# A change to a kernel

A Trainium2 kernel in raw Bass for eight cores. Each change is traced through the code before it is run; then its result is given, and at the end why.

## The inputs

From the reference program:

~~~python
D_MODEL = 1024
BATCH = 16
SEQ = 4096
DEPTH = 2
DEC_BATCH = 8
DEC_SEQ = 64
PAST_LEN = 4096
D_MIX = D_MODEL
POOL_WIDTH = D_MIX // 2
POOL_GROUPS = 4
POOL_GROUP_DIM = POOL_WIDTH // POOL_GROUPS
POOL_WINDOWS = (2, 4, 8, 16)
POOL_KEEP = max(POOL_WINDOWS) - 1
SGU_WIDTH = D_MIX - POOL_WIDTH
SGU_HEADS = 4
SGU_HEAD_DIM = SGU_WIDTH // SGU_HEADS
SGU_CHUNK = 128
D_IN = POOL_WIDTH + 2 * SGU_WIDTH
D_FF = 4 * D_MODEL
N_MOD = 6
EPS = 1e-6
def setup_inputs(seed: int = 0) -> dict:
    key = jax.random.key(seed)
    ks = jax.random.split(key, 20)
    f32 = jnp.float32
    nrm = lambda k, shape: jax.random.normal(k, shape, f32)
    return {
        "x_prompt": nrm(ks[0], (BATCH, SEQ, D_MODEL)),
        "x_sample": nrm(ks[1], (DEC_BATCH, DEC_SEQ, D_MODEL)),
        "state_pool": nrm(ks[2], (DEPTH, DEC_BATCH, POOL_KEEP, POOL_WIDTH)),
        "c_prompt": nrm(ks[3], (BATCH, D_MODEL)),
        "c_sample": nrm(ks[4], (DEC_BATCH, D_MODEL)),
        "w_ada": nrm(ks[5], (DEPTH, D_MODEL, N_MOD * D_MODEL)) * (0.5 * D_MODEL ** -0.5),
        "b_ada": nrm(ks[6], (DEPTH, N_MOD * D_MODEL)) * 0.02,
        "norm_mix_g": 1.0 + 0.05 * nrm(ks[7], (DEPTH, D_MODEL)),
        "w_in": nrm(ks[8], (DEPTH, D_MODEL, D_IN)) * D_MODEL ** -0.5,
        "w_pool": nrm(ks[9], (DEPTH, POOL_GROUPS, POOL_GROUP_DIM, POOL_GROUP_DIM)) * POOL_GROUP_DIM ** -0.5,
        "pool_scale": 1.0 + 0.1 * nrm(ks[10], (DEPTH, POOL_WIDTH)),
        "v_norm_g": 1.0 + 0.05 * nrm(ks[11], (DEPTH, SGU_WIDTH)),
        "v_norm_b": 0.02 * nrm(ks[12], (DEPTH, SGU_WIDTH)),
        "w_spatial": nrm(ks[13], (DEPTH, SGU_HEADS, SGU_CHUNK, SGU_CHUNK)) * SGU_CHUNK ** -0.5,
        "b_spatial": 1.0 + 0.1 * nrm(ks[14], (DEPTH, SGU_HEADS, SGU_CHUNK)),
        "w_out": nrm(ks[15], (DEPTH, D_MIX, D_MODEL)) * D_MIX ** -0.5,
        "norm_ffn_g": 1.0 + 0.05 * nrm(ks[16], (DEPTH, D_MODEL)),
        "w_ff1": nrm(ks[17], (DEPTH, D_MODEL, D_FF)) * D_MODEL ** -0.5,
        "w_ff2": nrm(ks[18], (DEPTH, D_FF, D_MODEL)) * D_FF ** -0.5,
        "final_norm_g": 1.0 + 0.05 * nrm(ks[19], (D_MODEL,)),
    }
~~~

## The kernel

This version passes the check below. Parts that the changes do not touch are left out, as marked.

~~~python
import numpy as np
from contextlib import ExitStack
import concourse.bass as bass
import concourse.mybir as mybir
from concourse.bass_utils import run_bass_kernel_spmd
F32 = mybir.dt.float32
BF16 = mybir.dt.bfloat16
AF = mybir.ActivationFunctionType
ALU = mybir.AluOpType
NCORES = 8
D = 1024
KD = 8
DEPTH = 2
SEQ = 4096
DEC = 64
NTOK = 2 * SEQ + DEC
TILE = 1024
TILEW = TILE + 64
SUB = 512
EPS = 1e-6
RING = 5
NTI = 8
NTL = NTI * DEPTH
# ... lines 24 to 37 left out
class Sub:
    def __init__(self, ti, s):
        self.s = s
        if s == 2:
            self.c0, self.n, self.xj, self.q, self.b = TILE, DEC, 3, None, 2
            self.sample, self.start, self.end, self.g0 = True, False, True, 2 * SEQ
        else:
            self.q = 2 * ti + s
            t0 = (ti % 4) * TILE + s * SUB
            self.c0, self.n, self.xj, self.b = s * SUB, SUB, self.q % 3, ti // 4
            self.sample, self.start, self.end = False, t0 == 0, t0 + SUB == SEQ
            self.g0 = self.b * SEQ + t0
        self.cn = min(128, self.n)
        self.nch = self.n // self.cn
def subs_of(ti):
    return [Sub(ti, s) for s in range(3 if ti == NTI - 1 else 2)]
def norm_order():
    yield (0, 0, 1)
    for i in range(NTL):
        more = (2,) if i // DEPTH == NTI - 1 else ()
        for s in (1,) + more:
            yield (i, s, 1)
        for s in (0, 1) + more:
            yield (i, s, 2)
        if i % 2 == 0:
            if i > 0:
                yield (i - 1, 1, 0)
            yield (i + 1, 0, 1)
        else:
# ... lines 67 to 78 stand in the diff
    dt_in = lambda n, s: nc.dram_tensor(n, s, F32, kind="ExternalInput").ap()
    dt_out = lambda n, s: nc.dram_tensor(n, s, F32, kind="ExternalOutput").ap()
    x_fm = dt_in("x_fm", [128, KD, NTOK])
    smallp_d = dt_in("smallp", [128, NSMALL])
# ... lines 83 to 87 left out
    statein_d = dt_in("statein", [128, DEPTH * 4 * 16])
    w_ada = dt_in("w_ada", [DEPTH, D, 6 * D])
# ... lines 90 to 95 left out
    vout = dt_out("vout", [DEPTH, DEC, 512])
    with ExitStack() as es:
        sb = lambda n, s, d: es.enter_context(nc.sbuf_tensor(n, s, d))
        sem = lambda n: es.enter_context(nc.semaphore(n))
        xs = [sb("xs%d" % j, [128, KD, SUB], F32) for j in range(3)] + [sb("xs3", [128, KD, DEC], F32)]
# ... lines 101 to 132 left out
        statein = sb("statein_sb", [128, DEPTH, 4, 16], F32)
# ... lines 134 to 138 left out
        bsr = [xs[2][:, l, :] for l in range(DEPTH)]
        bank_full = [sem("bank_full%d" % b) for b in range(NBANK)]
        bank_free = [sem("bank_free%d" % b) for b in range(NBANK)]
        ring_full = [sem("ring_full%d" % j) for j in range(RING)]
        x_in = [[sem("x_in%d%d" % (j, k)) for k in range(KD)] for j in range(4)]
        y_out = [[sem("y_out%d%d" % (j, k)) for k in range(KD)] for j in range(4)]
        small_in, state_in, bs_in = sem("small_in"), sem("state_in"), sem("bs_in")
# ... lines 146 to 160 left out
        FREES = []
        def bank(key):
            G[key] = len(G)
            return G[key] % NBANK, G[key] // NBANK
        def full(key):
            return bank_full[G[key] % NBANK], G[key] // NBANK + 1
        def evicted(key):
            return bank_free[G[key] % NBANK], G[key] // NBANK + 1
        def col(c):
            return smallp[:, c:c + 1]
        def sub_no(i, s):
            return 2 * i + s + (1 if i == NTL - 1 else 0)
        def chunks_before(i, s):
            n = 4 * (2 * i + min(s, 2))
            return n + (1 if i == NTL - 1 else 0)
        def tensor_program(e):
            count = {"block": 0, "f1": 0}
            def block_ready(kk):
                i = count["block"]
# ... lines 180 to 187 stand in the diff
                    e.wait_ge(bank_free[b], nb)
                return b
            def spatial_bias(l):
                b = bank_ready(("bt", l))
                for hh in range(4):
                    ins = e.matmul(ps[b][:, hh * 128:(hh + 1) * 128], ones[:, :], WT[:, l * 4 + hh, :], start=True, stop=True)
                ins.then_inc(bank_full[b], 1)
            def ada_block(l, j):
                blk = block_ready(8)
                b = bank_ready(("ada", l, j))
                for m in range(4):
                    for k in range(KD):
                        ins = e.matmul(ps[b][:, m * 3:m * 3 + 3], blk[:, k, m * 128:(m + 1) * 128], scb[:, k, :],
                                       start=k == 0, stop=k == KD - 1)
                ins.then_inc(bank_full[b], 1)
                block_freed(("ada", l, j))
            def stats(i, sub, which):
                n, no = sub.n, NORM_NO[(i, sub.s, which)]
                b = bank_ready(("st", i, sub.s, which))
                for q in range(2):
                    e.wait_ge(sum_step, 3 * (2 * no + q + 1))
                    ins = e.matmul(ps[b][:, :n], ones[:, :], sums[no % 2][q][:, :n], start=q == 0, stop=q == 1)
                ins.then_inc(bank_full[b], 1)
            def pool_in(i, sub, blk):
                for g in range(4):
                    b = bank_ready(("a", i, sub.s, g))
                    for k in range(KD):
                        ins = e.matmul(ps[b][:, :sub.n], blk[:, k, g * 128:(g + 1) * 128], h[:, k, sub.c0:sub.c0 + sub.n],
                                       start=k == 0, stop=k == KD - 1)
                    ins.then_inc(bank_full[b], 1)
# ... lines 218 to 232 left out
            def spatial(i, sub):
                l, cn = i % DEPTH, sub.cn
                e.wait_ge(n_done, chunks_before(i, sub.s) + sub.nch)
                for hh in range(4):
                    b = bank_ready(("sp", i, sub.s, hh))
                    for c in range(sub.nch):
                        ins = e.matmul(ps[b][:, c * cn:(c + 1) * cn], n_t[0:cn, c, hh * 128:(hh + 1) * 128],
                                       WT[0:cn, l * 4 + hh, 0:cn], start=True, stop=True)
                    ins.then_inc(bank_full[b], 1)
            def pool_map(i, sub):
                l, dd = i % DEPTH, (d_t2 if sub.s == 1 else d_t)
                for g in range(4):
                    b = bank_ready(("ya", i, sub.s, g))
                    e.wait_ge(d_done, 4 * sub_no(i, sub.s) + g + 1)
                    e.matmul(ps[b][:, :sub.n], wpool[:, l * 4 + g, :], dd[:, g, :sub.n], start=True,
                             stop=True).then_inc(bank_full[b], 1)
            def out_proj(i, sub, m, blk):
                if m == 0:
                    e.wait_ge(*evicted(("sp", i, sub.s, 3)))
                    e.wait_ge(yb_done, 4 * (sub_no(i, sub.s) + 1))
                    e.wait_ge(*evicted(("ya", i, sub.s, 3)))
                b = bank_ready(("o", i, sub.s, m))
                c = m % 4 * 128
                for k in range(KD):
                    ins = e.matmul(ps[b][:, :sub.n], blk[:, k, c:c + 128], yab[:, k, sub.c0:sub.c0 + sub.n],
                                   start=k == 0, stop=k == KD - 1)
                ins.then_inc(bank_full[b], 1)
# ... lines 260 to 270 left out
            def ff_down(i, half, sub, m, blk):
                if m == 0:
                    e.wait_ge(hid_done, F1_NO[(i, half, sub.s, 15)] + 1)
                b = bank_ready(("f2", i, half, sub.s, m))
                c = m % 2 * 128
                for fc in range(16):
                    ins = e.matmul(ps[b][:, :sub.n], blk[:, fc, c:c + 128], hid[:, fc, sub.c0:sub.c0 + sub.n],
                                   start=fc == 0, stop=fc == 15)
                ins.then_inc(bank_full[b], 1)
            e.wait_ge(ones_done, 1)
            e.wait_ge(scb_done, 1)
            for j in range(4):
                ada_block(0, j)
                if j == 1:
                    stats(0, Sub(0, 0), 1)
            for i in range(NTL):
                ti, l = divmod(i, DEPTH)
                subs = subs_of(ti)
                A, B, C = subs[0], subs[1], (subs[2] if len(subs) > 2 else None)
                late = l == 0 and ti > 0
                bV = block_ready(8)
                for c in range(4):
# ... lines 293 to 300 stand in the diff
                    e.wait_ge(wt_done, 1)
                    for l1 in range(DEPTH):
                        spatial_bias(l1)
                for c in range(4):
                    gate_v(i, B, bV, c)
                if C:
                    stats(i, C, 1)
                spatial(i, A)
                if i == 0:
                    e.wait_ge(wpool_in, 16)
                pool_map(i, A)
                pool_in(i, B, bA)
                gate_u(i, B, bU)
                if C:
# ... lines 315 to 337 stand in the diff
                        stats(i, A, 2)
                if C:
                    for m in range(8):
                        out_proj(i, C, m, bO[m // 4])
                block_freed(("o", i, subs[-1].s, 3))
                block_freed(("o", i, subs[-1].s, 7))
                f1 = []
                for sub in subs:
                    for fc in range(12):
                        if sub is A and fc % 4 == 0:
                            f1.append(block_ready(8))
                        ff_up(i, 0, sub, fc, f1[fc // 4])
                        if sub is A and fc == 2:
                            stats(i, B, 2)
                        if C and sub is B and fc == 1:
# ... lines 353 to 370 stand in the diff
                        for m in range(mb * 2, mb * 2 + 2):
# ... lines 372 to 378 stand in the diff
                    blk = block_ready(8)
                    for sub in subs:
                        for fc in range(fb * 4, fb * 4 + 4):
# ... lines 382 to 388 stand in the diff
                for sub in subs:
                    for m in range(2):
# ... lines 391 to 402 stand in the diff
                        if l == 0:
# ... lines 404 to 417 stand in the diff
                e.preload_act_table_set(name)
            def square(i, sub, which, k):
                n, no = sub.n, count["sq"]
                count["sq"] += 1
                if k % 4 == 0 and no:
                    e.wait_ge(sum_step, 3 * (no // 4))
                if which == 2:
                    e.wait_ge(*evicted(("o", i, sub.s, k)))
                elif which == 1 and i % DEPTH == 0:
                    e.wait_ge(x_in[sub.xj][k], 16 if sub.sample else 16 * (sub.q // 3 + 1))
                else:
                    e.wait_ge(*evicted(("f2", i - which, 1, sub.s, k)))
                e.activation(out=sf[k % 4][:, :n], in_=xs[sub.xj][:, k, :n], func=AF.Square).then_inc(sq_done, 1)
            def root(i, sub, which):
                no, n = NORM_NO[(i, sub.s, which)], sub.n
                if no >= 2:
                    j, s, w = NORM_AT[no - 2]
                    if w:
                        e.wait_ge(nf_done, 8 * (H_NO[(j, s, w)] + 1))
                    else:
                        e.wait_ge(fin_done, 8 * (fin_no(j, s) + 1))
                key = ("st", i, sub.s, which)
                b, r = G[key] % NBANK, rs[no % 2]
                e.wait_ge(*full(key))
                e.activation(out=r[:, :n], in_=ps[b][:, :n], func=AF.Ln, bias=EPS, scale=1.0 / D).then_inc(bank_free[b], 1)
                e.wait_ge(*evicted(key))
                e.activation(out=r[:, :n], in_=r[:, :n], func=AF.Exp, scale=-0.5).then_inc(rs_inv, 1)
            def affine(i, sub, which, k):
# ... lines 446 to 448 left out
                if k == 0:
# ... lines 450 to 455 left out
                    elif i > 0 and not (sub.sample and i == NTL - 2):
# ... lines 457 to 460 left out
            def pool_in(i, sub, g):
                b = G[("a", i, sub.s, g)] % NBANK
                if g == 0:
                    e.wait_ge(halo_in, sub_no(i, sub.s) + 1)
                e.wait_ge(*full(("a", i, sub.s, g)))
                e.activation(out=a_sub[:, g, 16:16 + sub.n], in_=ps[b][:, :sub.n], func=AF.Identity).then_inc(bank_free[b], 1)
# ... lines 467 to 480 left out
            def gate_root(i, sub):
                no = sub_no(i, sub.s)
                e.wait_ge(mv_done, chunks_before(i, sub.s) + sub.nch)
                e.activation(out=sd[0:sub.cn, 0:sub.nch], in_=mv[0:sub.cn, 0:sub.nch, 1], func=AF.Ln, bias=EPS).then_inc(sd_ln, 1)
                e.wait_ge(sd_ln, no + 1)
                e.activation(out=sd[0:sub.cn, 0:sub.nch], in_=sd[0:sub.cn, 0:sub.nch], func=AF.Exp, scale=-0.5).then_inc(sd_inv, 1)
            def pool_map(i, sub):
                l = i % DEPTH
                for g in range(4):
                    b = G[("ya", i, sub.s, g)] % NBANK
                    e.wait_ge(*full(("ya", i, sub.s, g)))
                    e.activation(out=yab[:, g, sub.c0:sub.c0 + sub.n], in_=ps[b][:, :sub.n], func=AF.Identity,
                                 scale=col(C_PSC + l * 4 + g)).then_inc(bank_free[b], 1)
# ... lines 494 to 507 left out
            for k in range(KD):
                square(0, first, 1, k)
            root(0, first, 1)
            for k in range(KD):
                affine(0, first, 1, k)
            for k in range(KD):
                square(0, Sub(0, 1), 1, k)
            for i in range(NTL):
                ti, l = divmod(i, DEPTH)
                subs = subs_of(ti)
                A, B, C = subs[0], subs[1], (subs[2] if len(subs) > 2 else None)
                late = l == 0 and ti > 0
                if late:
                    table("gelu_and_others")
                    for k in range(4):
                        square(i, B, 1, k)
                    gate_v(i, A, 0)
                    gate_v(i, A, 1)
                    for k in range(4, 8):
                        square(i, B, 1, k)
# ... lines 528 to 530 left out
                    root(i, B, 1)
                    affine(i, B, 1, 0)
                    affine(i, B, 1, 1)
                    gate_root(i, A)
                    for g in range(4):
                        pool_in(i, A, g)
# ... lines 537 to 539 left out
                else:
                    root(i, B, 1)
# ... lines 542 to 553 left out
                    pool_in(i, A, 0)
                    affine(i, B, 1, 6)
                    pool_in(i, A, 1)
                    affine(i, B, 1, 7)
                    gate_root(i, A)
                    pool_in(i, A, 2)
                    pool_in(i, A, 3)
                table("gelu_and_others")
                gate_u(i, A)
                if C:
                    for k in range(KD):
                        square(i, C, 1, k)
# ... lines 566 to 577 stand in the diff
                table("gelu_and_others")
                gate_u(i, B)
                if C:
                    gate_v(i, C, 0)
                    for g in range(4):
                        pool_in(i, C, g)
                    gate_u(i, C)
# ... lines 585 to 596 stand in the diff
                    affine(i, A, 2, k)
                for k in range(KD):
                    square(i, B, 2, k)
                for fc in range(12):
                    ff_relu(i, 0, A, fc)
                    if fc == 2:
                        root(i, B, 2)
                    if 3 <= fc < 11:
                        affine(i, B, 2, fc - 3)
                if C:
                    for k in range(KD):
                        square(i, C, 2, k)
                for fc in range(12):
                    ff_relu(i, 0, B, fc)
                    if C and fc == 1:
                        root(i, C, 2)
# ... lines 613 to 617 left out
                for sub in subs:
                    for fc in range(12, 16):
                        ff_relu(i, 0, sub, fc)
                if late:
                    last = Sub(ti - 1, 1)
                    for k in range(KD):
                        square(i - 1, last, 0, k)
                    root(i - 1, last, 0)
                ahead = l == 1 and ti + 1 < NTI
                nxt = Sub(ti + 1, 0) if ahead else None
                for fb in range(4):
                    for sub in subs:
                        for fc in range(fb * 4, fb * 4 + 4):
                            ff_relu(i, 1, sub, fc)
                            if ahead and fb == 0:
                                square(i + 1, nxt, 1, sub.s * 4 + fc)
                            if ahead and fb == 2 and sub is A and fc == 8:
                                root(i + 1, nxt, 1)
                            if ahead and fb == 3 and sub is B:
# ... lines 637 to 640 left out
                if l == 0:
                    for k in range(KD):
                        square(i + 1, A, 1, k)
                    root(i + 1, A, 1)
                    for k in range(KD):
                        affine(i + 1, A, 1, k)
                    for k in range(KD):
                        square(i + 1, B, 1, k)
                else:
                    for k in range(KD):
# ... lines 651 to 661 stand in the diff
                key = ("ada", l, j)
                b = G[key] % NBANK
                e.wait_ge(*full(key))
                c = C_BADA + l * 48 + j * 4
                e.tensor_tensor(out=mod[:, l, j * 4:j * 4 + 4, :], in0=ps[b][:, 0:12].rearrange("p (j b) -> p j b", b=3),
                                in1=smallp[:, c:c + 4].unsqueeze(2).to_broadcast([128, 4, 3]), op=ALU.add).then_inc(bank_free[b], 1)
            def norm_scale(l, which):
                gm, j0, c = (gm1, 8, C_GMIX + l * 8) if which == 1 else (gm2, 32, C_GFFN + l * 8)
                e.wait_ge(*evicted(("ada", l, j0 // 4)))
                e.wait_ge(*evicted(("ada", l, j0 // 4 + 1)))
                e.scalar_tensor_tensor(out=gm[:, l, :, :], in0=mod[:, l, j0:j0 + 8, :], scalar=1.0,
                                       in1=smallp[:, c:c + 8].unsqueeze(2).to_broadcast([128, 8, 3]), op0=ALU.add,
                                       op1=ALU.mult).then_inc(gm_done, 1)
            def sum_up(i, sub, which, k):
                if k % 4 == 0:
                    return
                n, no = sub.n, NORM_NO[(i, sub.s, which)]
                step = 3 * (2 * no + k // 4) + k % 4 - 1
                e.wait_ge(sq_done, 8 * no + k + 1)
                if k % 4 > 1:
                    e.wait_ge(sum_step, step)
                if k % 4 == 3:
                    if no >= 2:
                        j, s, w = NORM_AT[no - 2]
                        e.wait_ge(*full(("st", j, s, w)))
                    out = sums[no % 2][k // 4]
                else:
                    out = sf[0]
                e.tensor_tensor(out=out[:, :n], in0=sf[0][:, :n], in1=sf[k % 4][:, :n], op=ALU.add).then_inc(sum_step, 1)
            def norm_rows(i, sub, which, k):
# ... lines 692 to 696 left out
                e.tensor_tensor(out=nf[f % NNF][:, :n], in0=xs[sub.xj][:, k, :n], in1=rs[no % 2][:, :n],
                                op=ALU.mult).then_inc(nf_done, 1)
            def norm_final(i, sub, k):
                n, no, x = sub.n, NORM_NO[(i, sub.s, 0)], xs[sub.xj]
                e.wait_ge(rs_inv, no + 1)
                e.scalar_tensor_tensor(out=x[:, k, :n], in0=x[:, k, :n], scalar=col(C_GFIN + k), in1=rs[no % 2][:, :n],
                                       op0=ALU.mult, op1=ALU.mult).then_inc(fin_done, 1)
            def halo_before(i, sub):
# ... lines 705 to 708 left out
                if sub.sample:
                    e.wait_ge(state_in, 16)
                    e.tensor_copy(out=a_sub[:, :, 0:16], in_=statein[:, l, :, :]).then_inc(halo_in, 1)
# ... lines 712 to 721 left out
            def pooling(i, sub, g):
# ... lines 723 to 765 left out
            def gate_norm(i, sub):
                l, cn, no = i % DEPTH, sub.cn, sub_no(i, sub.s)
                e.wait_ge(sd_inv, no + 1)
                if sub.s:
                    e.wait_ge(*full(("sp", i, sub.s - 1, 3)))
                for c in range(sub.nch):
                    e.tensor_scalar(n_t[0:cn, c, :], vg[c][0:cn, :], mv[0:cn, c, 0:1], sd[0:cn, c:c + 1], ALU.subtract,
                                    ALU.mult).then_inc(n_done, 1)
# ... lines 774 to 783 left out
            def spatial(i, sub, hh):
                l, n, cn, nch = i % DEPTH, sub.n, sub.cn, sub.nch
# ... lines 786 to 789 left out
                e.wait_ge(*full(("sp", i, sub.s, hh)))
# ... lines 791 to 794 left out
                e.wait_ge(*evicted(("sp", i, sub.s, hh)))
                e.wait_ge(*evicted(("u", i, sub.s, hh)))
                e.tensor_tensor(out=yab[:, 4 + hh, sub.c0:sub.c0 + n], in0=sgu[:, :n], in1=u_t[:, hh, sub.c0:sub.c0 + n],
                                op=ALU.mult).then_inc(yb_done, 1)
            def residual(key, sub, m, gate):
                n, x, l = sub.n, xs[sub.xj], key[1] % DEPTH
                b = G[key] % NBANK
                if key[1] < DEPTH:
                    e.wait_ge(*evicted(("ada", l, (gate + m) // 4)))
                e.wait_ge(*full(key))
                e.scalar_tensor_tensor(out=x[:, m, :n], in0=ps[b][:, :n], scalar=mod[:, l, gate + m, sub.b:sub.b + 1],
                                       in1=x[:, m, :n], op0=ALU.mult, op1=ALU.add).then_inc(bank_free[b], 1)
            def mixed(i, sub, m):
                residual(("o", i, sub.s, m), sub, m, 16)
            def channel(i, half, sub, m):
                residual(("f2", i, half, sub.s, m), sub, m, 40)
# ... lines 811 to 819 left out
            def spatial_bias(l):
# ... lines 821 to 823 left out
                for hh in range(4):
                    e.scalar_tensor_tensor(out=Bt[:, l * 4 + hh, :], in0=ps[b][:, hh * 128:(hh + 1) * 128],
                                           scalar=col(C_BV + l * 4 + hh), in1=bsr[l][:, hh * 128:(hh + 1) * 128],
# ... lines 827 to 831 left out
            for k in range(KD):
                sum_up(0, first, 1, k)
            for j in range(4):
                modulation(0, j)
            norm_scale(0, 1)
            for k in range(KD):
                norm_rows(0, first, 1, k)
            for k in range(KD):
                sum_up(0, Sub(0, 1), 1, k)
            for i in range(NTL):
                ti, l = divmod(i, DEPTH)
                subs = subs_of(ti)
                A, B, C = subs[0], subs[1], (subs[2] if len(subs) > 2 else None)
                late = l == 0 and ti > 0
                halo_before(i, A)
                if late:
                    for k in range(KD):
                        sum_up(i, B, 1, k)
# ... lines 850 to 853 left out
                else:
                    for c in range(4):
                        norm_rows(i, B, 1, 2 * c)
                        norm_rows(i, B, 1, 2 * c + 1)
# ... lines 858 to 863 stand in the diff
                    pooling(i, A, g)
                halo_after(i, A)
                halo_before(i, B)
                if C:
                    for k in range(KD):
                        sum_up(i, C, 1, k)
# ... lines 870 to 884 stand in the diff
                    halo_before(i, C)
                    gate_stats(i, C, 0)
                    for g in range(4):
# ... lines 888 to 898 stand in the diff
                if C:
                    gate_norm(i, C)
                    for hh in range(4):
                        spatial(i, C, hh)
                    gate_result(i, C)
                for m in range(4, 8):
                    mixed(i, A, m)
                    sum_up(i, A, 2, m - 1)
                sum_up(i, A, 2, 7)
                mixed(i, B, 0)
                for k in range(KD):
                    norm_rows(i, A, 2, k)
                    if k in (2, 4, 6):
                        mixed(i, B, k // 2)
                for m in range(4, 8):
                    mixed(i, B, m)
                    sum_up(i, B, 2, m - 3)
                for k in range(5, 8):
                    sum_up(i, B, 2, k)
                if C:
                    for m in range(8):
                        mixed(i, C, m)
# ... lines 921 to 924 left out
                if C:
                    for k in range(KD):
                        sum_up(i, C, 2, k)
                for fc in range(12):
                    if C and 2 <= fc < 10:
                        norm_rows(i, C, 2, fc - 2)
                    ff_square(i, 0, B, fc)
# ... lines 932 to 947 stand in the diff
                        for m in range(mb * 2, mb * 2 + 2):
                            channel(i, 0, sub, m)
                            if late and mb >= 2 and not sub.sample:
                                norm_final(i - 1, last, (mb - 2) * 4 + sub.s * 2 + m % 2)
                    if late and mb == 0:
# ... lines 953 to 960 stand in the diff
                for fb in range(4):
                    for sub in subs:
                        for fc in range(fb * 4, fb * 4 + 4):
                            ff_square(i, 1, sub, fc)
                            if ahead and fb == 0:
                                sum_up(i + 1, nxt, 1, sub.s * 4 + fc)
# ... lines 967 to 975 stand in the diff
                for sub in subs:
# ... lines 977 to 988 stand in the diff
                        norm_rows(i + 1, A, 1, k)
                    else:
# ... lines 991 to 996 stand in the diff
                        sum_up(i + 1, B, 1, k)
                channel(i, 1, B, 6)
                if l == 0:
                    sum_up(i + 1, B, 1, 5)
                channel(i, 1, B, 7)
                if l == 0:
                    sum_up(i + 1, B, 1, 6)
                    sum_up(i + 1, B, 1, 7)
# ... lines 1005 to 1019 stand in the diff
                i = count["block"]
                count["block"] += 1
                if i >= RING:
                    e.wait_ge(*full(FREES[i - RING]))
                e.dma_start(out=ring[i % RING][:, :].rearrange("p (k n) -> p k n", k=kk), in_=src).then_inc(ring_full[i % RING], 16)
            def load_k(w, l, i):
                load(w[l, :, i * 512:(i + 1) * 512].rearrange("(k p) n -> p k n", p=128), 8)
            def load_f2(l, half, mb):
                load(w_ff2[l, half * 2048:(half + 1) * 2048, mb * 256:(mb + 1) * 256].rearrange("(f p) n -> p f n", p=128), 16)
            for j in range(4):
                load_k(w_ada, 0, j)
            for i in range(NTL):
                l = i % DEPTH
                load_k(w_in, l, 2)
                if i == 0:
# ... lines 1035 to 1068 stand in the diff
            def x_load(q, k):
                t = (q // 8) * SEQ + (q % 8) * SUB
                e.dma_start(out=xs[q % 3][:, k, :], in_=x_fm[:, k, t:t + SUB]).then_inc(x_in[q % 3][k], 16)
            def y_store(i, sub, k):
                e.wait_ge(fin_done, 8 * fin_no(i, sub.s) + k + 1)
                e.dma_start(out=y_fm[:, k, sub.g0:sub.g0 + sub.n], in_=xs[sub.xj][:, k, 0:sub.n]).then_inc(y_out[sub.xj][k], 16)
# ... lines 1075 to 1085 stand in the diff
                l = i % DEPTH
                keep = halo_s if sub.sample else halo
                po = pool_out.rearrange("p (b l g c) -> p b l g c", b=3, l=DEPTH, g=4)[:, sub.b, l, :, :]
                e.wait_ge(halo_out, sub_no(i, sub.s) + 1)
                e.dma_start(out=po, in_=keep[:, l, :, :]).then_inc(pool_stored[sub.b][l], 16)
# ... lines 1091 to 1106 stand in the diff
                for sub in subs:
                    if sub.end:
                        pool_store(i, sub)
                    if sub.sample:
                        e.wait_ge(d_done, 4 * (sub_no(i, 2) + 1))
                        e.dma_start(out=pa[0:DEC, 0:512], in_=gbrow_d[l:l + 1, 0:512].partition_broadcast(DEC)).then_inc(gb_loaded, 16)
                        e.dma_start(out=pb[0:DEC, 0:512], in_=gbrow_d[l:l + 1, 512:1024].partition_broadcast(DEC)).then_inc(gb_loaded, 16)
                        e.wait_ge(gb_done, l + 1)
                        e.dma_start(out=vout[l, :, :], in_=vg[0][0:DEC, :]).then_inc(v_stored, 16)
                if l == 0 and ti > 0:
# ... lines 1117 to 1123 stand in the diff
            for j, n in enumerate((6, 5, 5, 1)):
                for k in range(KD):
                    e.wait_ge(y_out[j][k], 16 * n)
            for b in range(3):
# ... lines 1128 to 1139 left out
def kernel(x_prompt, x_sample, state_pool, c_prompt, c_sample, w_ada, b_ada, norm_mix_g, w_in,
# ... lines 1141 to 1143 left out
    A = lambda a: np.ascontiguousarray(np.asarray(a, dtype=f32))
    x_prompt, x_sample, state_pool = A(x_prompt), A(x_sample), A(state_pool)
    c_prompt, c_sample = A(c_prompt), A(c_sample)
    w_ada, w_in, w_out, w_ff1, w_ff2 = A(w_ada), A(w_in), A(w_out), A(w_ff1), A(w_ff2)
# ... lines 1148 to 1168 left out
    for i in range(NCORES):
        xt = np.concatenate([x_prompt[2 * i], x_prompt[2 * i + 1], x_sample[i]], axis=0)
        x_fm = np.ascontiguousarray(xt.reshape(NTOK, KD, 128).transpose(2, 1, 0))
# ... lines 1172 to 1176 left out
        in_maps.append({
            "x_fm": x_fm, "smallp": sp, "bsrow": bsrow, "gbrow": gbrow, "maskt": maskt, "wspT": wspT,
            "wpool_l": wpool_l, "statein": np.ascontiguousarray(st.reshape(128, -1)),
            "w_ada": w_ada, "w_in": w_in, "w_out": w_out, "w_ff1": w_ff1, "w_ff2": w_ff2,
# ... lines 1181 to 1201 left out
~~~

## The check

Each version is built for the chip and then run in the instruction-level simulator with its race detector on. The run must end, and the outputs must be finite and agree with the reference within bounds. A version can fail by a data race, a semaphore race, a deadlock, NaN or inf, wrong values, a read of memory that it has not written, or a refusal by the build. The simulator fills memory that was never written with NaN and refuses most reads of bytes that still belong to an earlier tile. The race detector takes semaphore waits and drains, with what follows from them, as order. Queue order serves between TensorE's matmuls and transposes, except in the row-tile case below; on another engine it does not order a compute instruction's write after an earlier compute instruction's read, whatever the distance. It also counts as data races, when nothing orders them, two engines on one PSUM bank and 32-partition quadrant, reads included; two matmuls from different row tiles of one tiling mode into one bank and quadrant; and two Pool instructions in which different Q7 cores both read or both write the same 16 partitions, the cores being counted from each operand's start partition. A wait on an engine's compute instruction covers its earlier compute instructions. Most reads of SBUF or PSUM bytes last written under another tensor's name are refused, padding included.

## Change 1, to the kernel above

~~~diff
--- before.py
+++ after.py
@@ -67,12 +67,14 @@
             if i + 1 < NTL:
                 yield (i + 1, 0, 1)
             yield (i, 0, 0)
+    yield (NTL - 1, 2, 0)
     yield (NTL - 1, 1, 0)
-    yield (NTL - 1, 2, 0)
 NORM_NO = {key: n for n, key in enumerate(norm_order())}
 NORM_AT = list(norm_order())
 H_NO = {key: n for n, key in enumerate(k for k in NORM_AT if k[2])}
 def fin_no(i, s):
+    if i // DEPTH == NTI - 1 and s:
+        return 2 * (i // DEPTH) + 3 - s
     return 2 * (i // DEPTH) + s
 def build_nc():
     nc = bass.Bass("TRN2", target_bir_lowering=False)
@@ -180,8 +182,11 @@
                 count["block"] += 1
                 e.wait_ge(ring_full[i % RING], 16 * (i // RING + 1))
                 return ring[i % RING][:, :].rearrange("p (k n) -> p k n", k=kk)
-            def block_freed(key):
-                FREES.append(key)
+            def block_freed(key, at=None):
+                if at is None:
+                    FREES.append(key)
+                else:
+                    FREES.insert(at, key)
             def bank_ready(key):
                 b, nb = bank(key)
                 if nb:
@@ -293,8 +298,12 @@
                     gate_v(i, A, bV, c)
                     if c == (3 if late else 1):
                         stats(i, B, 1)
+                if i == 0:
+                    ada_block(0, 4)
                 bA = block_ready(8)
                 pool_in(i, A, bA)
+                if i == 0:
+                    ada_block(0, 5)
                 bU = block_ready(8)
                 gate_u(i, A, bU)
                 if i == 0:
@@ -315,23 +324,23 @@
                     gate_v(i, C, bV, 0)
                     pool_in(i, C, bA)
                     gate_u(i, C, bU)
-                block_freed(("v", i, subs[-1].s, subs[-1].nch - 1))
-                block_freed(("a", i, subs[-1].s, 3))
+                block_freed(("v", i, subs[-1].s, subs[-1].nch - 1), 4 if i == 0 else None)
+                block_freed(("a", i, subs[-1].s, 3), 6 if i == 0 else None)
                 block_freed(("u", i, subs[-1].s, 3))
                 if i == 0:
-                    for j in range(4, 10):
+                    for j in range(6, 10):
                         ada_block(0, j)
                 spatial(i, B)
                 bO = [block_ready(8)]
-                for m in range(4):
-                    out_proj(i, A, m, bO[0])
-                pool_map(i, B)
-                if C:
-                    spatial(i, C)
-                    pool_map(i, C)
-                bO.append(block_ready(8))
-                for m in range(4, 8):
-                    out_proj(i, A, m, bO[1])
+                for m in range(8):
+                    if m == 4:
+                        bO.append(block_ready(8))
+                    out_proj(i, A, m, bO[m // 4])
+                    if m == 5:
+                        pool_map(i, B)
+                        if C:
+                            spatial(i, C)
+                            pool_map(i, C)
                 for m in range(8):
                     out_proj(i, B, m, bO[m // 4])
                     if m == 1:
@@ -353,18 +362,14 @@
                             stats(i, C, 2)
                 for fb in range(3):
                     block_freed(("f1", i, 0, subs[-1].s, fb * 4 + 3))
-                if i == 0:
-                    ada_block(1, 0)
-                    ada_block(1, 1)
                 blk = block_ready(8)
                 for sub in subs:
                     for fc in range(12, 16):
                         ff_up(i, 0, sub, fc, blk)
                 block_freed(("f1", i, 0, subs[-1].s, 15))
-                if i == 0:
-                    ada_block(1, 2)
-                    ada_block(0, 10)
-                    ada_block(0, 11)
+                if i < DEPTH:
+                    ada_block(l, 10)
+                    ada_block(l, 11)
                 for mb in range(4):
                     blk = block_ready(16)
                     for sub in subs:
@@ -372,7 +377,7 @@
                             ff_down(i, 0, sub, m, blk)
                     block_freed(("f2", i, 0, subs[-1].s, mb * 2 + 1))
                     if i == 0:
-                        ada_block(1, 3 + mb)
+                        ada_block(1, mb)
                     if late and mb == 1:
                         stats(i - 1, Sub(ti - 1, 1), 0)
                 for fb in range(4):
@@ -382,7 +387,7 @@
                             ff_up(i, 1, sub, fc, blk)
                     block_freed(("f1", i, 1, subs[-1].s, fb * 4 + 3))
                     if i == 0:
-                        ada_block(1, 7 + fb)
+                        ada_block(1, 4 + fb)
                     if l == 1 and fb == 1 and ti + 1 < NTI:
                         stats(i + 1, Sub(ti + 1, 0), 1)
                 blk = block_ready(16)
@@ -391,12 +396,16 @@
                         ff_down(i, 1, sub, m, blk)
                 block_freed(("f2", i, 1, subs[-1].s, 1))
                 if i == 0:
-                    ada_block(1, 11)
+                    ada_block(1, 8)
+                    ada_block(1, 9)
                 f2 = []
                 for m in range(2, 8):
                     if m % 2 == 0:
                         f2.append(block_ready(16))
                     ff_down(i, 1, A, m, f2[m // 2 - 1])
+                if C:
+                    for m in range(2, 8):
+                        ff_down(i, 1, C, m, f2[m // 2 - 1])
                 for m in range(2, 8):
                     ff_down(i, 1, B, m, f2[m // 2 - 1])
                     if m == 2:
@@ -404,14 +413,11 @@
                             stats(i + 1, A, 1)
                         else:
                             stats(i, A, 0)
-                if C:
-                    for m in range(2, 8):
-                        ff_down(i, 1, C, m, f2[m // 2 - 1])
-                        if l == 1 and m == 5:
-                            stats(i, B, 0)
+                    if C and l == 1 and m == 4:
+                        stats(i, C, 0)
                 for mb in range(1, 4):
-                    block_freed(("f2", i, 1, subs[-1].s, mb * 2 + 1))
-            stats(NTL - 1, C, 0)
+                    block_freed(("f2", i, 1, 1, mb * 2 + 1))
+            stats(NTL - 1, B, 0)
         def scalar_program(e):
             count = {"nf": 0, "rf": 0, "sq": 0}
             def table(name):
@@ -566,12 +572,14 @@
                 for c in range(4):
                     gate_v(i, B, c)
                 table("natural_log_exp_and_others")
-                gate_root(i, B)
                 if C:
                     root(i, C, 1)
                 pool_map(i, A)
-                for g in range(4):
-                    pool_in(i, B, g)
+                pool_in(i, B, 0)
+                pool_in(i, B, 1)
+                gate_root(i, B)
+                pool_in(i, B, 2)
+                pool_in(i, B, 3)
                 if C:
                     for k in range(KD):
                         affine(i, C, 1, k)
@@ -585,12 +593,10 @@
                 table("natural_log_exp_and_others")
                 if C:
                     gate_root(i, C)
-                for k in range(4):
-                    square(i, A, 2, k)
                 pool_map(i, B)
                 if C:
                     pool_map(i, C)
-                for k in range(4, 8):
+                for k in range(KD):
                     square(i, A, 2, k)
                 root(i, A, 2)
                 for k in range(KD):
@@ -651,11 +657,11 @@
                         square(i, A, 0, k)
                     root(i, A, 0)
             for k in range(KD):
+                square(NTL - 1, C, 0, k)
+            root(NTL - 1, C, 0)
+            for k in range(KD):
                 square(NTL - 1, B, 0, k)
             root(NTL - 1, B, 0)
-            for k in range(KD):
-                square(NTL - 1, C, 0, k)
-            root(NTL - 1, C, 0)
         def vector_program(e):
             count = {"nf": 0, "step": 0, "fix": 0}
             def modulation(l, j):
@@ -858,6 +864,8 @@
                         gate_stats(i, A, c)
                 if i == 0:
                     spatial_weights()
+                    modulation(0, 4)
+                    modulation(0, 5)
                 pooling(i, A, 0)
                 gate_norm(i, A)
                 for g in range(1, 4):
@@ -870,15 +878,16 @@
                 if i == 0:
                     spatial_bias(0)
                     spatial_bias(1)
+                for hh in range(4):
+                    spatial(i, A, hh)
                 for c in range(4):
                     gate_stats(i, B, c)
-                for hh in range(4):
-                    spatial(i, A, hh)
+                pooling(i, B, 0)
                 gate_norm(i, B)
                 if C:
                     for k in range(KD):
                         norm_rows(i, C, 1, k)
-                for g in range(4):
+                for g in range(1, 4):
                     pooling(i, B, g)
                 halo_after(i, B)
                 if C:
@@ -888,11 +897,12 @@
                         pooling(i, C, g)
                     halo_after(i, C)
                 if i == 0:
-                    for j in range(4, 10):
+                    for j in range(6, 10):
                         modulation(0, j)
                     norm_scale(0, 2)
+                for hh in range(4):
+                    spatial(i, B, hh)
                 for m in range(4):
-                    spatial(i, B, m)
                     mixed(i, A, m)
                     if m > 1:
                         sum_up(i, A, 2, m - 1)
@@ -932,16 +942,12 @@
                 if C:
                     for fc in range(12):
                         ff_square(i, 0, C, fc)
-                if i == 0:
-                    modulation(1, 0)
-                    modulation(1, 1)
                 for sub in subs:
                     for fc in range(12, 16):
                         ff_square(i, 0, sub, fc)
-                if i == 0:
-                    modulation(1, 2)
-                    modulation(0, 10)
-                    modulation(0, 11)
+                if i < DEPTH:
+                    modulation(l, 10)
+                    modulation(l, 11)
                 last = Sub(ti - 1, 1) if late else None
                 for mb in range(4):
                     for sub in subs:
@@ -953,8 +959,8 @@
                         for k in range(KD):
                             sum_up(i - 1, last, 0, k)
                     if i == 0:
-                        modulation(1, 3 + mb)
-                        if mb == 0:
+                        modulation(1, mb)
+                        if mb == 3:
                             norm_scale(1, 1)
                 ahead = l == 1 and ti + 1 < NTI
                 nxt = Sub(ti + 1, 0) if ahead else None
@@ -967,9 +973,7 @@
                             if ahead and fb == 3 and sub is B:
                                 norm_rows(i + 1, nxt, 1, fc - 12)
                     if i == 0:
-                        modulation(1, 7 + fb)
-                        if fb == 2:
-                            norm_scale(1, 2)
+                        modulation(1, 4 + fb)
                 if ahead:
                     for k in range(4, 8):
                         norm_rows(i + 1, nxt, 1, k)
@@ -977,12 +981,20 @@
                     for m in range(2):
                         channel(i, 1, sub, m)
                 if i == 0:
-                    modulation(1, 11)
+                    modulation(1, 8)
+                    modulation(1, 9)
+                    norm_scale(1, 2)
                 after, which = (i + 1, 1) if l == 0 else (i, 0)
                 for m in range(2, 8):
                     channel(i, 1, A, m)
                     sum_up(after, A, which, m - 1)
                 sum_up(after, A, which, 7)
+                if C:
+                    for m in range(2, 8):
+                        channel(i, 1, C, m)
+                if i == NTL - 1:
+                    for k in range(KD):
+                        sum_up(i, C, 0, k)
                 channel(i, 1, B, 2)
                 for k in range(KD):
                     if l == 0:
@@ -991,6 +1003,9 @@
                         norm_final(i, A, k)
                     if k in (2, 6):
                         channel(i, 1, B, 3 if k == 2 else 4)
+                if i == NTL - 1:
+                    for k in range(KD):
+                        norm_final(i, C, k)
                 channel(i, 1, B, 5)
                 if l == 0:
                     for k in range(4):
@@ -1005,15 +1020,8 @@
                 if i == NTL - 1:
                     for k in range(KD):
                         sum_up(i, B, 0, k)
-                if C:
-                    for m in range(2, 8):
-                        channel(i, 1, C, m)
             for k in range(KD):
                 norm_final(NTL - 1, B, k)
-            for k in range(KD):
-                sum_up(NTL - 1, C, 0, k)
-            for k in range(KD):
-                norm_final(NTL - 1, C, k)
         def gpsimd_program(e):
             count = {"block": 0}
             def load(src, kk):
@@ -1035,34 +1043,35 @@
                     e.dma_start(out=WTraw, in_=wspT_d.rearrange("p (a t) -> p a t", t=128)).then_inc(wsp_in, 16)
                     e.dma_start(out=maskb[:, :], in_=maskt_d[:, :]).then_inc(wsp_in, 16)
                     e.dma_start(out=wpool[:, :, :], in_=wpool_d.rearrange("p (a t) -> p a t", t=128)).then_inc(wpool_in, 16)
+                if i == 0:
+                    load_k(w_ada, 0, 4)
                 load_k(w_in, l, 0)
+                if i == 0:
+                    load_k(w_ada, 0, 5)
                 load_k(w_in, l, 1)
                 if i == 0:
-                    for j in range(4, 10):
+                    for j in range(6, 10):
                         load_k(w_ada, 0, j)
                 for j in range(2):
                     load_k(w_out, l, j)
                 for fb in range(3):
                     load_k(w_ff1, l, fb)
-                if i == 0:
-                    load_k(w_ada, 1, 0)
-                    load_k(w_ada, 1, 1)
                 load_k(w_ff1, l, 3)
-                if i == 0:
-                    load_k(w_ada, 1, 2)
-                    load_k(w_ada, 0, 10)
-                    load_k(w_ada, 0, 11)
+                if i < DEPTH:
+                    load_k(w_ada, l, 10)
+                    load_k(w_ada, l, 11)
                 for mb in range(4):
                     load_f2(l, 0, mb)
                     if i == 0:
-                        load_k(w_ada, 1, 3 + mb)
+                        load_k(w_ada, 1, mb)
                 for fb in range(4):
                     load_k(w_ff1, l, 4 + fb)
                     if i == 0:
-                        load_k(w_ada, 1, 7 + fb)
+                        load_k(w_ada, 1, 4 + fb)
                 load_f2(l, 1, 0)
                 if i == 0:
-                    load_k(w_ada, 1, 11)
+                    load_k(w_ada, 1, 8)
+                    load_k(w_ada, 1, 9)
                 for mb in range(1, 4):
                     load_f2(l, 1, mb)
         def sync_program(e):
@@ -1075,11 +1084,8 @@
             def swap(i, sub):
                 for k in range(KD):
                     y_store(i, sub, k)
-                    if k >= 2 and sub.q + 3 < 2 * NTI:
-                        e.wait_ge(y_out[sub.xj][k - 2], 16 * (sub.q // 3 + 1))
-                        x_load(sub.q + 3, k - 2)
                 if sub.q + 3 < 2 * NTI:
-                    for k in range(KD - 2, KD):
+                    for k in range(KD):
                         e.wait_ge(y_out[sub.xj][k], 16 * (sub.q // 3 + 1))
                         x_load(sub.q + 3, k)
             def pool_store(i, sub):
@@ -1091,16 +1097,17 @@
             e.dma_start(out=smallp[:, :], in_=smallp_d[:, :]).then_inc(small_in, 16)
             for k in range(KD):
                 x_load(0, k)
-            e.dma_start(out=statein[:, :, :, :], in_=statein_d.rearrange("p (l g c) -> p l g c", l=DEPTH, g=4)).then_inc(state_in, 16)
+            e.wait_ge(ring_full[2], 16)
+            for k in range(KD):
+                x_load(1, k)
             for l in range(DEPTH):
                 e.dma_start(out=bsr[l], in_=bsrow_d[l:l + 1, :].partition_broadcast(128)).then_inc(bs_in, 16)
-            for k in range(KD):
-                x_load(1, k)
-            for k in range(KD):
-                e.dma_start(out=xs[3][:, k, :], in_=x_fm[:, k, 2 * SEQ:2 * SEQ + DEC]).then_inc(x_in[3][k], 16)
             e.wait_ge(bt_done, 4 * DEPTH)
             for k in range(KD):
                 x_load(2, k)
+            e.dma_start(out=statein[:, :, :, :], in_=statein_d.rearrange("p (l g c) -> p l g c", l=DEPTH, g=4)).then_inc(state_in, 16)
+            for k in range(KD):
+                e.dma_start(out=xs[3][:, k, :], in_=x_fm[:, k, 2 * SEQ:2 * SEQ + DEC]).then_inc(x_in[3][k], 16)
             for i in range(NTL):
                 ti, l = divmod(i, DEPTH)
                 subs = subs_of(ti)
@@ -1117,7 +1124,7 @@
                     swap(i - 1, Sub(ti - 1, 1))
                 if l == 1:
                     swap(i, subs[0])
-            for s in (1, 2):
+            for s in (2, 1):
                 last = Sub(NTI - 1, s)
                 for k in range(KD):
                     y_store(NTL - 1, last, k)
~~~

### Trace

1. The diff, hunk by hunk.
 - `norm_order`/`fin_no`: the last pair swaps to C then B; `fin_no(15,·)` becomes 14, 16, 15 for s=0, 1, 2.
 - `block_freed(key, at)`: inserts into `FREES`.
 - Tensor: ada 4 and 5 of layer 0 move forward; `pool_map(B)`, `spatial(C)` and `pool_map(C)` move behind `out_proj(A, 5)`; layer 1 ada blocks shift; `ff_down` C goes before B; final stats are reordered.
 - Scalar: `gate_root(B)` moves between `pool_in` calls, squares of A follow `pool_map`, final squares swap.
 - Vector: modulations follow the ada blocks; `spatial(A)` precedes `gate_stats(B)`; `pooling(B,0)` precedes `gate_norm(B)`; all four `spatial(B)` precede `mixed(A,0)`; C's channel and final norm move forward.
 - GpSimd: load order.
 - Sync: input loads, `swap`, final stores.

2. Ring order at i=0. Loads: ada0-3 are 0-3, w_in 2 is 4, ada4 is 5, w_in 0 is 6, ada5 is 7, w_in 1 is 8, ada6-9 are 9-12. Does `FREES` match? Appends give ada0-3, ada4, ada5; inserting v at 4 gives v, ada4, ada5 at 4-6; inserting a at 6 puts ada5 at 7; u is 8. The match is exact. Load 9 waits for v of B, which the PE reaches before asking for ada6. This closes.

3. Later ring order. PE: f1 block 3, ada(l,10), ada(l,11), then f2 mb with ada(1,mb), f1 4+fb with ada(1,4+fb), f2 half 1 block 0, ada(1,8), ada(1,9), then three f2 blocks. The gpsimd lines give the same sequence for i=0, and ada(1,10), ada(1,11) at i=1. `block_freed(("f2", i, 1, 1, mb*2+1))` names B, now the last reader of those blocks.

4. Is each modulation ready before use? `norm_scale(1,1)` follows modulation(1,3) and waits for ada 2 and 3; `norm_scale(1,2)` follows modulations 8 and 9. `residual` with gate 40 waits for ada 10 or 11, and at i=1 vector issues `modulation(l,10)` before the first `channel`. The order of the `gm_done` increments is unchanged.

5. Early banks, with NBANK taken as 8, since its line is left out and each `ps[b]` holds 512 fp32, one 2 KiB bank. By the Trainium skill's PSUM page there are eight banks per partition. Allocation: ada0, ada1, st, ada2, ada3 are 0-4; v0, v1 are 5-6, st B 7, v2, v3 8-9, ada4 10, a0-3 11-14, ada5 15, u0-3 16-19. ada4 reuses the bank of the first stats, freed by `root`. ada5 reuses st B's, freed by `root(0,B,1)`. u2 reuses ada4's, freed by `modulation(0,4)`, which vector reaches after `gate_stats(A)`. No circle here.

6. End of kernel at i=15. PE allocates A2-7, C2-7, B2, stA, B3, B4, stC, B5-7, stB. Can `sum_up(C)` starve? It needs squares of C, which follow `root(A)`, which needs stA. stA reuses A7's bank, already evicted by `channel(A,7)`. stC reuses C4's, evicted before `sum_up(C)`. `root(C)` waits on the norm two back, (15,2,2). `root(B)` waits for `fin_done` of A. `norm_final` runs A, C, B, as `fin_no` 14, 15, 16 says. This closes.

7. Sync. `x_load(1)` now waits `ring_full[2]` ≥ 16, from ada2's load, which waits for nothing. xs[2] is loaded after `bt_done`, as its bsr aliases require. statein and xs[3] are loaded before `halo_before(C)` and `square(C)` wait on them.

8. Scalar `gate_root(B)` waits for `mv_done` of B; vector produces it after `spatial(A)`, whose inputs come from `gate_u(A)` and PE `spatial(A)`, both issued earlier. `pooling(B,0)` wants a pool input that scalar issues before `gate_root(B)`. This closes as far as printed lines go; parts of `gate_stats` and `pooling` are left out.

9. The moved out_proj block without C, i=0..13. From sp B: spB 0-3, oA0-5 4-9, yaB 10-13, oA6, oA7 14-15. yaB0-3 reuse slots 2-5: spB2, spB3, oA0, oA1. Vector runs `spatial(B)` for hh 0..3, then `mixed(A,0..3)`, so they come free. oA6 and oA7 reuse oA2, oA3. It moves on.

10. The same block with C: `subs_of(7)` gives three subs, so i=14 first. PE order from the new lines:
`if m == 5: pool_map(i, B); if C: spatial(i, C); pool_map(i, C)`.
Relative slots: spB 0-3, oA0-5 4-9, yaB 10-13, spC0-3 14-17, yaC 18-21, oA6 22.
With eight banks, spC0 reuses slot 6 (oA2), spC1 slot 7 (oA3), spC2 slot 8 (oA4), spC3 slot 9 (oA5). PE's `bank_ready(("sp", i, 2, 2))` does `e.wait_ge(bank_free[b], nb)` for oA4's eviction.

11. Who evicts oA4? Only `residual` in `mixed(i, A, 4)` on vector. Vector's order: `spatial(B)` ×4, `mixed(A,0..3)`, then `if C: gate_norm(i, C); for hh in range(4): spatial(i, C, hh); gate_result(i, C)`, and only then `for m in range(4, 8): mixed(i, A, m)`. Vector's `spatial(C, 2)` does `e.wait_ge(*full(("sp", i, sub.s, hh)))`, the matmul PE has not issued. So PE waits for vector's `mixed(A,4)`, and vector sits before it waiting for PE's spC2.

12. Could another line break the circle? `bank_free` for oA4 is raised only by the residual's `then_inc`. Scalar does not evict "o" banks. In the old order the slots were oA0-3 4-7, yaB 8-11, spC 12-15, so spC reused oA0-3, all evicted by `mixed(A,0..3)`; the moved two projections shift that by two. With seven or six banks spC still lands on oA4 or oA5, and more than eight of this width do not exist. The question ends in a closed cycle.

13. Weighing: steps 2 to 8 give no fault on the printed lines. Steps 10 and 11 give a wait cycle between the TensorE and VectorE queues, certain on every schedule once i=14 is reached. The forecast is that the run stops there and does not end.

Verdict before the run: it deadlocks (chance of passing: 3 in 100).

### Result

The version deadlocked.

~~~text
DeadlockException: Deadlock detected!
simulate(): machine quiescent with 5 timeline(s) still parked — deadlock:
  Core 0: PE waits for DVE, DVE waits for ACT, ACT waits for PE.
  Core 0: PE is stuck at I-24203 (EventSemaphore, just before kernel.py:244): n_done (Sem210) is 120 and must be >= 121. DVE I-45217 (TensorScalarPtr, kernel.py:778) would add 1, but comes 9 instructions after I-45208, where DVE is stuck; 9 more instructions would add to it.
  Core 0: DVE is stuck at I-45208 (EventSemaphore, just before kernel.py:696): sq_done (Sem195) is 576 and must be >= 578. ACT I-35179 (Activation, kernel.py:436) would add 1, but comes 10 instructions after I-35169, where ACT is stuck; 103 more instructions would add to it.
  Core 0: ACT is stuck at I-35169 (EventSemaphore, just before kernel.py:498): bank_full5 (Sem105) is 285 and must be >= 286. PE I-24214 (Matmult, kernel.py:252) would add 1, but comes 11 instructions after I-24203, where PE is stuck; 50 more instructions would add to it.
  Core 0: PL is stuck at I-47325 (EventSemaphore, just before kernel.py:1032): bank_full7 (Sem107) is 285 and must be >= 288. PE I-24220 (Matmult, kernel.py:252) would add 1, but comes 17 instructions after I-24203, where PE is stuck; 50 more instructions would add to it.
  Core 0: SP is stuck at I-47860 (EventSemaphore, just before kernel.py:1122): gb_done (Sem215) is 0 and must be >= 1. DVE I-45248 (TensorTensor, kernel.py:789) would add 1, but comes 40 instructions after I-45208, where DVE is stuck; 1 more instruction would add to it.
~~~

## Trying a fix

At i=14 PE waits in spatial(C) for n_done 121, which is 4 * (28 + 2) + 1. gate_norm(C) adds it, but DVE is earlier, in sum_up(A, 2, 1): sq_done 578 is 8 * 72 + 2. ACT owes that square behind pool_map(C), and waits for its first bank_full5, 11 instructions behind PE's wait. Moving square(i, A, 2, 0..3) behind pool_map(C) closes this cycle. Steps 10 and 11 name another one, still waiting behind it: spC2 needs oA4's bank, released only after spatial(C) on DVE. A repair must supply the four squares before pool_map(C), and this one also puts spC before oA4. Moving only the C calls ahead would leave gate_norm(C) dependent on yaB issued later, so pool_map(B) accompanies them when C exists.

~~~diff
--- before.py
+++ after.py
@@ -337,5 +337,5 @@
                         bO.append(block_ready(8))
                     out_proj(i, A, m, bO[m // 4])
-                    if m == 5:
+                    if m == (3 if C else 5):
                         pool_map(i, B)
                         if C:
@@ -595,7 +595,9 @@
                     gate_root(i, C)
                 pool_map(i, B)
+                for k in range(4):
+                    square(i, A, 2, k)
                 if C:
                     pool_map(i, C)
-                for k in range(KD):
+                for k in range(4, 8):
                     square(i, A, 2, k)
                 root(i, A, 2)
~~~

With C the slots become spB 0-3, oA0-3 4-7, yaB 8-11, spC 12-15, yaC 16-19. spC reuses banks released by mixed(A,0..3), and yaC those released by pool_map(B). Squares 0-3 need only those four mixed calls, so gate_norm(C) is reached. Tiles without C keep the changed order. The main risk is a fault in the untested tail of i=14 and i=15, whose reordered C, B norms and stores appear consistent. Chance of passing: 88 in 100.

The patched version passed the check.

The run confirms that both cycles are gone; it was not on a chip, and neither hunk ran alone. The patch cures the fault, giving up, only where C exists, `pool_map(i, B)` behind `out_proj(i, A, 5)` and the squares as one block.

"A repair must supply the four squares": `sum_up` 1 and 2 need squares 0 to 2, and VectorE's mixed loop was another place. "need only those four mixed calls": they also stand behind `pool_map(i, B)`.

## Why change 1 failed

The rule comes from the code and the message: each queue keeps its order, so a wait whose increment lies behind that same wait, followed through the other queues, never ends. The Trainium skill's page on hangs names unsatisfiable semaphore waits; a chip would hang too.

Before the change, squares 0 to 3 stood ahead of both `pool_map` calls, enough for the two `sum_up` calls ahead of `gate_norm(i, C)`.

The second cycle follows a rule of bank reuse: a new group may not need a bank whose eviction the evicting engine reaches only after reading that group. Four projections of A ahead of `spatial(i, C)` kept its banks on those that `mixed(i, A, 0..3)` frees; six did not.

The trace in hindsight. The forecast of a deadlock was right, but by a cycle that the run never reached. Step 10 found the place, i=14 with C, but passed over the first wait of tensor `spatial`, on `n_done`.
Step 11, "PE waits for vector's `mixed(A,4)`" and "waiting for PE's spC2": TensorE stops before spC0, and VectorE stops after `mixed(i, A, 2)`, before `spatial(i, C, hh)`. The order that step 11 gives for VectorE leaves out the `sum_up` calls between the `mixed` calls, and no step followed their wait to the squares that now stand behind `pool_map(i, C)`.
Step 13, "a wait cycle between the TensorE and VectorE queues": in the reported cycle ScalarE is the third member.
The circle of steps 10 to 12 recounts correctly (spC2 at slot 16 on oA4's slot 8) and would close once the first were opened. No run had the first cycle opened alone; the patched version removes both.
Step 5's guess at NBANK agrees with the `bank_full7` of the message and with eight banks. Step 8 rested partly on left-out lines.

To carry over. When activations are moved behind a bank read on one queue, follow every wait of the producer of that bank through all engines, including the first wait of each helper, for the tile with the extra sub-block. Then recount the banks there, since a second cycle can stand behind the first.
